# A change to a kernel

A Trainium2 kernel in raw Bass. Each change is traced through the code before it is run; then its result is given, and at the end why.

## The inputs

From the reference program:

~~~python
D_MODEL = 1024
BATCH = 1
SEQ = 512
DEPTH = 1
MOBA_HEADS = 8
MOBA_HEAD_DIM = 64
MOBA_BLOCK = 256
MOBA_TOPK = 3
MOBA_Q_CHUNK = 32
GLA_HEADS = 4
GLA_DK = D_MODEL // 2 // GLA_HEADS
GLA_DV = D_MODEL // GLA_HEADS
GLA_GATE_RANK = 16
GLA_GATE_TAU = 16.0
GLA_CHUNK = 64
T5_BUCKETS = 32
T5_MAX_DIST = 128
D_FF = 4 * D_MODEL
EPS = 1e-6
MOBA_WIDTH = MOBA_HEADS * MOBA_HEAD_DIM
GLA_K_WIDTH = GLA_HEADS * GLA_DK
GLA_V_WIDTH = GLA_HEADS * GLA_DV
IN_SPLIT_SIZES = (MOBA_WIDTH, MOBA_WIDTH, MOBA_WIDTH,
                  GLA_K_WIDTH, GLA_K_WIDTH, GLA_V_WIDTH, GLA_GATE_RANK, GLA_V_WIDTH,
                  D_MODEL, D_MODEL)
IN_SPLIT_POINTS = tuple(sum(IN_SPLIT_SIZES[:i + 1]) for i in range(len(IN_SPLIT_SIZES) - 1))
D_IN = sum(IN_SPLIT_SIZES)
DEPTH_2 = 2
FOX_HEADS = 8
FOX_HEAD_DIM = 64
FOX_WIDTH = FOX_HEADS * FOX_HEAD_DIM
RET_HEADS = 4
RET_HEAD_DIM = 128
RET_WIDTH = RET_HEADS * RET_HEAD_DIM
MIX_WIDTH = FOX_WIDTH + RET_WIDTH
D_FF_2 = 4 * D_MODEL
def setup_inputs(seed=0):
    out = dict(first_inputs(seed))
    for name, value in second_inputs(seed + 1).items():
        if name != "x":
            out[name + "_2"] = value
    return out
def setup_inputs(seed=0):
    import zlib
    import numpy as np
    out = dict(_drawn_inputs(seed))
    spreads = {}
    factors = {'moba_q_norm_g': 8.0,
     'moba_k_norm_g': 8.0,
     'gla_gate_bias': 3.581,
     'gla_out_norm_g': 3.25,
     'ret_gn_g_2': 8.0}
    for name, (base, spread) in spreads.items():
        noise = np.random.default_rng([zlib.crc32(name.encode()), seed]).standard_normal(out[name].shape)
        drawn = base * np.exp(spread * noise) if base else spread * noise
        out[name] = jnp.asarray(drawn.astype(out[name].dtype))
    for name, factor in factors.items():
        out[name] = (out[name] * factor).astype(out[name].dtype)
    return out
~~~

## The kernel

This version passes the check below. Parts that the changes do not touch are left out, as marked.

~~~python
from contextlib import ExitStack
import numpy as np
import concourse.bass as bass
from concourse import mybir
F32 = mybir.dt.float32
F32R = mybir.dt.float32r
BF16 = mybir.dt.bfloat16
U32 = mybir.dt.uint32
ALU = mybir.AluOpType
ACT = mybir.ActivationFunctionType
AX = mybir.AxisListType
KB = 1024
# ... lines 13 to 15 left out
V_G1, V_G2, V_MQ, V_MK, V_GB, V_GO, V_LN1G, V_LN1B, V_LN2G, V_LN2B, V_RG, V_BF, V_T5, V_END = (
# ... lines 17 to 54 left out
    def op(self, fn, *waits, sem=None, inc=1, signal=True):
        need = {}
        for s, v in flat(waits):
            if v > self.seen.get(s, 0):
                need[s] = max(need.get(s, 0), v)
        self.seen.update(need)
        s = (sem or self.sem) if signal else None
        if s:
            s.n += inc
        self.ops.append((list(need.items()), fn, s, inc))
        return (s, s.n) if s else None
# ... lines 66 to 72 left out
def build(nc, xT, w_in, gate_up, w_bm, w_bg, w_out, w_up, w_down, w_in2, w_out2, w_ff1, w_ff2,
          consts, params, out, vrev, cneg):
    ctx = ExitStack()
    with ctx:
# ... lines 77 to 81 left out
        PE, V, A, G, SP = (Queue(sem(n)) for n in ("s_pe", "s_dve", "s_act", "s_pool", "s_sp"))
# ... lines 83 to 96 left out
        onec = at("onec", g0 + 1.5, [128, 128])
# ... lines 98 to 105 left out
        accq = at("accq", g0 + 9, [128, S])
        g0 -= 1
        H = at("H", g0 + 12, [128, 8, S])
# ... lines 109 to 112 left out
        banks = [ctx.enter_context(nc.psum_tensor(f"ps{i}", [128, 512], F32)) for i in range(8)]
        free = [None] * 8
        def done(*queues):
            return [(q.sem, q.sem.n) for q in queues]
# ... lines 117 to 178 left out
        state = {"slab": 0, "prep": 0, "use": 0, "bank": 0, "ahead": 3}
        ring_free = [0, 1, 2, 3]
        def load_slab():
# ... lines 182 to 185 left out
            for part, (v, nk, ncol, o) in enumerate(slabs[n]):
# ... lines 187 to 189 left out
                st_landed[n, part] = SP.op(lambda e, dst=dst, v=v: e.dma_start(dst, v), st_free[n % 2],
                                           sem=s_first if n == 0 and part else s_st[n % 2], inc=16)
# ... lines 192 to 202 left out
        def release(i, t):
            w_free[slot[i]] = t
            if slot[i] < 4 or state["ahead"] > 3:
                ring_free.append(slot[i])
        def prepare():
            i = state["prep"]
            if i == len(pieces) or not ring_free:
                return
            state["prep"] += 1
            u = slot[i] = ring_free.pop(0)
            n, part, (k0, k1, c0, c1), last = pieces[i]
            _, nk, ncol, o = slabs[n][part]
            src = stage[n % 2][:, o:o + nk * ncol].rearrange("p (k c) -> p k c", k=nk)[:, k0:k1, c0:c1]
            size = (k1 - k0) * (c1 - c0)
            m = c1 - c0
            if m <= 16:
                both = wh[u][:, 0:8 * (32 + m)].rearrange("p (k c) -> p k c", k=8)
                hi, lo = both[:, :, 0:m], both[:, :, 32:32 + m]
            else:
                hi, lo = (w[u][:, 0:size].rearrange("p (k c) -> p k c", k=k1 - k0) for w in (wh, wl))
            t_hi = A.op(lambda e: e.activation(hi, src, ACT.Copy), st_landed[n, part], w_free[u], sem=s_whi)
            t_lo = V.op(lambda e: e.tensor_tensor(lo, src, hi.bitcast(F32), ALU.subtract),
                          st_landed[n, part], t_hi, w_free[u], sem=s_wlo)
            if m <= 16:
                t_lo = [t_lo, V.op(lambda e: e.memset(both[:, :, m:32].bitcast(F32), 0.0), w_free[u], sem=s_wlo)]
            w_tok[i] = (both if m <= 16 else hi, lo, t_hi, t_lo)
            if last:
                st_free[n % 2] = [t_hi, t_lo]
                load_slab()
        def piece(ahead=None, more=0):
            i = state["use"]
            state["use"] += 1
            most = max(state["prep"] + 1 + (i + 1) % 2, i + 1) + more
            while state["prep"] < min(i + (ahead or state["ahead"]) + more, len(pieces), most) and ring_free:
                prepare()
            return i, w_tok[i]
# ... lines 239 to 241 left out
        P, Q = Act(Phi, Plo), Act(Qhi, Qlo)
        def product(o, w, k, c, x, kx, first, last, *waits, tok=slice(0, S), t_x=None):
            hi, lo, t_hi, t_lo = w
            PE.op(lambda e: e.matmul(o, hi[:, k, c], x.hi[:, kx, tok], start=first, stop=False),
                  t_hi, t_x or x.t[kx], list(waits), signal=False)
            PE.op(lambda e: e.matmul(o, hi[:, k, c], x.lo[:, kx, tok], start=False, stop=False), signal=False)
            return PE.op(lambda e: e.matmul(o, lo[:, k, c], x.hi[:, kx, tok], start=False, stop=last),
                         t_lo, sem=s_wpe, signal=last)
        def next_bank():
            b = state["bank"] % 4
            state["bank"] += 1
            return b
        def gemm(x, nk, evac, more=0):
            i, w = piece(more=more)
            width = w[0].shape[2]
            for c0 in range(0, width, 128):
                m = min(128, width - c0)
                b = next_bank()
                o = banks[b][0:m, :]
                for k in range(nk):
                    t = product(o, w, k, slice(c0, c0 + m), x, k, k == 0, k == nk - 1, free[b] if k == 0 else None)
                    tick()
                free[b] = evac(o, t)
            x.free = t
            release(i, t)
# ... lines 267 to 282 left out
        def gemm_pair(x, evac0, evac1, order=range(8), between=None):
            two = [(piece(), next_bank()) for _ in range(2)]
# ... lines 285 to 335 left out
        pending = []
# ... lines 337 to 361 left out
        def split(x, k, src, t_src, sc=None, after=None):
            hi, lo = x.hi[:, k, :], x.lo[:, k, :]
# ... lines 364 to 378 left out
        t_x = []
# ... lines 380 to 403 left out
        for k in range(8):
# ... lines 405 to 407 left out
            t_s = A.op(lambda e, k=k: e.activation(sq[k % 2][:, :], H[:, k, :], ACT.Square), t_x[k // 2], sq_free[k % 2])
# ... lines 409 to 449 left out
        def t5_bias():
# ... lines 451 to 458 left out
            return G.op(lambda e: e.dma_start(vrev.rearrange("h (a b) c -> (h a) b c", b=8), many), t, sem=s_c[8], inc=16)
        s_E = [sem(f"s_E{i}") for i in range(2)]
        t_E, E_free = {}, {}
        def load_E(h, *waits):
            src = bass.AP(tensor=vrev.tensor, offset=vrev.offset + 127 + h * 128 * 640, ap=[[639, 128], [1, S]])
            t_E[h] = G.op(lambda e: e.dma_start(Eb[h % 2][:, :], src), list(waits), sem=s_E[h % 2], inc=16)
# ... lines 465 to 471 left out
        class Heads:
# ... lines 473 to 484 left out
            def queries(self, j, src, t, sc, *waits):
                wait = [self.room(j), list(waits)]
                ts = []
                for h in (2 * j, 2 * j + 1):
                    qs, r, other = self.tiles(h)[0], hp(h), hp(h + 1)
                    hi, x = qs[r, :], src[r, :]
                    t1 = A.op(lambda e, hi=hi, x=x: e.activation(hi, x, ACT.Copy, scale=sc), t, wait)
# ... lines 492 to 496 left out
            def keys(self, j, src, t, *waits):
                wait = [self.room(j), list(waits)]
                ts = []
                for h in (2 * j, 2 * j + 1):
                    _, kh, kl = self.tiles(h)
                    r, other, s = hp(h), hp(h + 1), s_dup[j % 2][h % 2]
                    hi, lo, x = kh[r, :], kl[r, :], src[r, :]
                    t1 = A.op(lambda e, hi=hi, x=x: e.activation(hi, x, ACT.Copy), t, wait)
                    t2 = V.op(lambda e, hi=hi, lo=lo, x=x: e.tensor_tensor(lo, x, hi.bitcast(F32), ALU.subtract), t1, t)
                    G.op(lambda e, hi=hi, kh=kh, other=other: e.dma_start(kh[other, :], hi), t1, wait, sem=s, inc=16)
                    t3 = G.op(lambda e, lo=lo, kl=kl, other=other: e.dma_start(kl[other, :], lo), t2, wait, sem=s, inc=16)
# ... lines 508 to 542 left out
        def softmax_heads(heads, vv, t_v, bias_of, finished):
# ... lines 544 to 548 left out
            def scores(n):
# ... lines 550 to 553 left out
                bias, t_b = biases[n]
# ... lines 555 to 578 left out
            def turn(n):
# ... lines 580 to 586 left out
                hi, lo = (x[:, i:4 * i + 1:3, :] for x in (hi_T, lo_T))
# ... lines 588 to 633 left out
        def split_values(vv, b, o, t, sc, *waits):
            o8 = o.rearrange("p (h d) -> p h d", h=8)
            hi, lo = vv[:, b, :, 0:64], vv[:, b, :, 64:128]
            t1 = A.op(lambda e: e.activation(hi, o8, ACT.Copy, scale=sc), t, list(waits))
# ... lines 638 to 640 left out
        def both_halves(dst, o, t, *waits):
            t1 = A.op(lambda e: e.activation(dst, o[64:128, :], ACT.Copy), t, list(waits))
# ... lines 643 to 648 left out
        def ev_val(m):
            def ev(o, t):
                t1 = V.op(lambda e: e.tensor_tensor(val[m % 2][:, :], o, rB[:, :], ALU.mult),
                          t, t_rB, t_xread, val_free[m % 2])
                after_ticks(2, lambda: qk_square(moba, m, t1))
                return t1
            return ev
        gemm_pair(P, ev_val(0), ev_val(1), between=first_scale)
# ... lines 657 to 679 left out
        def ev_gqk(j):
            def ev(o, t):
                t_gqk[j] = to_sb(gqk[:, j, :], t_rB)(o, t)
                return t_gqk[j]
            return ev
        for ev in (ev_val(2), ev_val(3), ev_gqk(0), ev_gqk(1), ev_val(4), ev_val(5), ev_gqk(2), ev_gqk(3),
                   ev_gqk(4), ev_val(6), ev_val(7), ev_gqk(5), ev_gqk(6), ev_gqk(7)):
            gemm(P, 8, ev)
        t_gv = []
        for half in range(2):
# ... lines 690 to 722 left out
        def gates(hd):
# ... lines 724 to 727 left out
            bias = prm[:, V_GB + hd:V_GB + hd + 1]
# ... lines 729 to 736 left out
            half = bass.AP(tensor=b16[:, :].tensor, offset=0, ap=[[S, 128], [128, 4], [1, 64]])
            end = bass.AP(tensor=b16[:, :].tensor, offset=63, ap=[[S, 128], [128, 4], [0, 64]])
            to = tm1[:, :].rearrange("p (n a c) -> p n a c", a=2, c=64)
            t_x = V.op(lambda e: e.tensor_tensor(to[:, :, 0, :], half, end, ALU.subtract), t_b)
            t_x = V.op(lambda e: e.tensor_copy(to[:, :, 1, :], b16[:, :].rearrange("p (n a c) -> p n a c", a=2, c=64)[:, :, 1, :]),
# ... lines 742 to 753 left out
        def gla():
# ... lines 755 to 760 left out
            for hd in range(4):
# ... lines 762 to 782 left out
                for n in range(3):
# ... lines 784 to 788 left out
                    if n:
                        t = V.op(lambda e, n=n, b=b: e.tensor_tensor(Sst[:, 4 + n, :], Sst[:, n, :], banks[b][:, 0:256],
                                                                     ALU.add), t, t_T[n], rd["T"])
                        free[b] = t
                        src = Sst[:, 4 + n, :]
                    t_T[n + 1] = A.op(lambda e, n=n, src=src, ge=ge: e.activation(Sst[:, n + 1, :], src, ACT.Copy,
                                                                           scale=ge[:, n:n + 1]), t, t_ge, rd["T"])
# ... lines 796 to 825 left out
                t = V.op(lambda e: e.tensor_tensor(sq[0][:, :], sq[0][:, :], sq[1][:, :], ALU.add), t_sq)
# ... lines 827 to 831 left out
                t = A.op(lambda e: e.activation(tB[:, :], banks[5][:, :], ACT.Ln, bias=epsc), tp, rb_free[0])
                free[5] = t
                t = A.op(lambda e: e.activation(sq[0][:, :], tB[:, :], ACT.Exp, scale=-0.5), t)
                rb_free[0] = t
                for vh in range(2):
                    o = on[:, 2 * hd + vh, :]
                    t2 = V.op(lambda e, o=o, vh=vh: e.scalar_tensor_tensor(
                        out=o, in0=o, scalar=prm[:, V_GO + vh:V_GO + vh + 1], in1=sq[0][:, :],
                        op0=ALU.mult, op1=ALU.mult), t)
# ... lines 841 to 845 left out
        for j in range(8):
            def ev(o, t, j=j):
                t_go[j] = V.op(lambda e: e.tensor_tensor(go[:, j, :], o, rB[:, :], ALU.mult), t, t_rB, t_moba)
                return t_go[j]
            gemm(P, 8, ev)
        for j in range(8):
            def ev(o, t, j=j):
                t_gm[j] = V.op(lambda e: e.tensor_tensor(gm[:, j, :], o, rB[:, :], ALU.mult), t, t_rB, t_moba)
                return t_gm[j]
            gemm(P, 8, ev)
# ... lines 856 to 858 left out
        def gate_output(j):
            s = sq[j % 2]
            t = A.op(lambda e: e.activation(s[:, :], go[:, j, :], ACT.Sigmoid), t_go[j], sq_free[j % 2])
            t = V.op(lambda e: e.tensor_tensor(s[:, :], go[:, j, :], s[:, :], ALU.mult), t)
            t = V.op(lambda e: e.tensor_tensor(go[:, j, :], on[:, j, :], s[:, :], ALU.mult), t, t_on)
# ... lines 864 to 867 left out
        t_gla = done(PE, V, A)
# ... lines 869 to 873 left out
        for j in range(8):
            def ev(o, t, j=j):
                t_gg[j] = V.op(lambda e: e.tensor_tensor(gh[:, j, :], o, rB[:, :], ALU.mult), t, t_gla)
                return t_gg[j]
            gemm(P, 8, ev)
        finish_background()
        background.append(spaced([lambda j=j: sigmoid_of(gh, j, t_gg) for j in range(8)], 1))
        background.append(spaced([lambda j=j: split(P, j, go[:, j, :], t_go[j]) for j in range(8)], 2))
        xr = at("xr", g0 + 60, [128, 8, S])
        t_x = SP.op(lambda e: e.dma_start(xr[:, :, :], xv),
                    done(PE, V, A), sem=s_c[10], inc=16)
        jj = [0]
        def ev_bm(o, t):
            j = jj[0]
            jj[0] += 1
            t_gm[j] = V.op(lambda e: e.tensor_tensor(gm[:, j, :], o, gm[:, j, :], ALU.mult), t, t_gm[j])
            return t_gm[j]
        for _ in range(4):
            gemm(Q, 4, ev_bm)
        finish_background()
        for j in range(8):
            def ev(o, t, j=j):
                t1 = V.op(lambda e: e.tensor_tensor(gh[:, j, :], o, gh[:, j, :], ALU.mult), t, t_gg[j])
                t2 = V.op(lambda e: e.tensor_tensor(gh[:, j, :], gh[:, j, :], gm[:, j, :], ALU.add), t1, t_gm[j])
                t_gg[j] = t2
                return t1
            gemm(P, 8, ev)
            split(Q, j, gh[:, j, :], t_gg[j])
        t_h = [None] * 8
        t_acc = None
        for j in range(8):
            def ev(o, t, j=j):
                t_h[j] = V.op(lambda e: e.tensor_tensor(H[:, j, :], o, xr[:, j, :], ALU.add), t, t_x, Q.t[j])
                return t_h[j]
            gemm(Q, 8, ev)
            split(P, j, H[:, j, :], t_h[j], prm[:, V_G2 + j:V_G2 + j + 1])
            s = sq[j % 2]
            t_s = A.op(lambda e, j=j, s=s: e.activation(s[:, :], H[:, j, :], ACT.Square), t_h[j], sq_free[j % 2])
            if j == 0:
                t_acc = V.op(lambda e: e.tensor_copy(accq[:, :], sq[0][:, :]), t_s, done(PE))
            else:
                t_acc = V.op(lambda e, s=s: e.tensor_tensor(accq[:, :], accq[:, :], s[:, :], ALU.add), t_s, t_acc)
# ... lines 916 to 918 left out
        def hidden(scale_tok=None):
            t_start = done(PE, V, A)
            rl_free, f_free = [t_start, t_start], [t_start, t_start]
            def up(j, o, t):
                r, f = rl[j % 2], fq2[j % 2]
                if scale_tok is None:
                    t_r = A.op(lambda e: e.activation(r[:, :], o, ACT.Relu), t, rl_free[j % 2])
                else:
                    t_r = V.op(lambda e: e.scalar_tensor_tensor(out=r[:, :], in0=o, scalar=0.0, in1=rB[:, :],
                                                                op0=ALU.max, op1=ALU.mult),
                               t, scale_tok, rl_free[j % 2])
                t = A.op(lambda e: e.activation(f[:, :], r[:, :], ACT.Square), t_r, f_free[j % 2])
                rl_free[j % 2] = t
                f_free[j % 2] = split(Q, j, f[:, :], t)
                return t_r
            return up
        def ff(up, first, begun, whole):
            for g in range(4):
                for j in range(begun if g == 0 else 0, 8):
                    gemm(P, 8, lambda o, t, j=j: up(j, o, t))
                for j in range(whole if g == 3 else 8):
                    def ev(o, t, j=j, g=g):
                        if first and g == 0:
                            t_h[j] = V.op(lambda e: e.scalar_tensor_tensor(
                                out=H[:, j, :], in0=H[:, j, :], scalar=first, in1=o, op0=ALU.mult, op1=ALU.add),
                                t, t_h[j])
                        else:
                            t_h[j] = V.op(lambda e: e.tensor_tensor(H[:, j, :], H[:, j, :], o, ALU.add), t, t_h[j])
                        return t_h[j]
                    if g == 3 and j == 0 and whole == 6:
                        narrow()
                    gemm(Q, 8, ev, more=int(g == 3 and whole == 5 and j == 4))
                    if g == 3:
                        yield j
        up1 = hidden(t_rB)
        widen(done(PE, V, A))
        gemm_pair(P, lambda o, t: up1(0, o, t), lambda o, t: up1(1, o, t), between=lambda: rms_scale(t_acc, done(V)))
        for j in ff(up1, None, 2, 6):
            split(P, j, H[:, j, :], t_h[j])
        for j in (6, 7):
            def ev(o, t, j=j):
                t_h[j] = V.op(lambda e: e.tensor_tensor(H[:, j, :], H[:, j, :], o, ALU.add), t, t_h[j])
                return t_h[j]
            gemm(Q, 8, ev)
            split(P, j, H[:, j, :], t_h[j])
        alpha = float(4 ** 0.25)
        d8 = at("d8", g0 + 36, [128, 8, S])
        acc2 = at("acc2", g0 + 70, [128, S])
# ... lines 967 to 969 left out
        halves = (slice(0, 256), slice(256, 512))
        class Norm:
            def __init__(self):
                self.start = done(PE, V, A)
                self.acc = self.acc2 = self.t_c = None
                self.pending, self.n, self.d = [], 0, [self.start] * 8
            def tile(self, j):
                if j == 0:
                    self.acc = V.op(lambda e: e.tensor_copy(accq[:, :], H[:, 0, :]), t_h[0], self.start)
                else:
                    self.acc = V.op(lambda e: e.tensor_tensor(accq[:, :], accq[:, :], H[:, j, :], ALU.add),
                                    t_h[j], self.acc)
# ... lines 982 to 984 left out
                for k in {2: (0,), 3: (1, 2), 4: (3, 4)}.get(j, ()):
                    self.deviate(k, slice(0, S))
            def centre(self):
                t = PE.op(lambda e: e.matmul(banks[4][:, :], onec[:, :], accq[:, :], start=True, stop=True),
                          self.acc, free[4])
                self.t_c = free[4] = A.op(lambda e: e.activation(cB[:, :], banks[4][:, :], ACT.Copy, scale=4.0),
                                          t, self.start)
                self.acc = [self.acc, t]
            def deviate(self, k, sl):
                t = V.op(lambda e: e.tensor_tensor(d8[:, k, sl], H[:, k, sl], cB[:, sl], ALU.subtract),
                         t_h[k], self.t_c, self.start)
                if k == 0:
                    self.acc2 = A.op(lambda e: e.activation(acc2[:, sl], d8[:, k, sl], ACT.Square), t, self.start)
                    self.d[k] = self.acc2
                    return
                s = sq[k % 2]
                t = A.op(lambda e: e.activation(s[:, sl], d8[:, k, sl], ACT.Square), t, sq_free[k % 2])
                self.d[k] = [self.d[k], t]
                self.pending.append((k, sl, s, t))
                if len(self.pending) > 1:
                    self.add()
            def add(self):
                while self.pending:
                    k, sl, s, t = self.pending.pop(0)
# ... lines 1009 to 1026 stand in the diff
            def minus(self, *ks):
                sl = self.sl
# ... lines 1029 to 1038 stand in the diff
                self.r = A.op(lambda e: e.activation(rB[:, sl], tB[:, sl], ACT.Exp, scale=-0.5), t, n.start)
            def times(self, *ks):
                sl = self.sl
                for k in ks:
# ... lines 1043 to 1058 stand in the diff
            low = [next_bank() for _ in range(3)]
            high = [next_bank(), 6, 7]
            A_, B_ = (Half(norm, sl, vg, vb, nxt is not None) for sl in halves)
            def part(p, hf, ks, then=True):
                sl, (i, w), b = halves[hf], tail[p], (low, high)[hf][p]
                for k in ks:
                    t = product(banks[b][:, sl], w, k, slice(0, 128), Q, k, k == 0, k == 7, free[b], tok=sl)
                if ks[-1] != 7:
                    return
                j = 5 + p
                if scale:
                    t1 = V.op(lambda e: e.scalar_tensor_tensor(out=H[:, j, sl], in0=H[:, j, sl], scalar=scale,
                                                               in1=banks[b][:, sl], op0=ALU.mult, op1=ALU.add),
                              t, t_h[j])
                else:
                    t1 = V.op(lambda e: e.tensor_tensor(H[:, j, sl], H[:, j, sl], banks[b][:, sl], ALU.add),
                              t, t_h[j])
                t_h[j] = [t_h[j], t1]
                free[b] = t1
# ... lines 1078 to 1153 stand in the diff
        PT = [at(f"x_PT{i}", g0 + 40 + 6.5 * i, [128, 13, 128], F32R) for i in range(2)]
        Cb = [at(f"x_Cb{i}", g0 + 16 + 2 * i, [128, S]) for i in range(2)]
        bi = [at(f"x_bi{i}", g0 + 20 + 2 * i, [128, S]) for i in range(2)]
        yf = at("x_yf", g0 + 24, [128, S])
        rb = at(f"x_rb", g0 + 26, [128, S])
        zf, lsg, lsb, one8 = (at(f"x_z{i}", g0 + 40 + 2 * i, [8, S])[:, :] for i in range(4))
        rqk = at(f"x_rqk", g0 + 82, [128, 6, S])
        rqk2 = at(f"x_rqk2", 96 + 8 + 4, [128, 2, S])
        rv = at(f"x_rv", 80 + 8, [128, 4, S])
        tab = at(f"x_tab", 96 + 8, [128, 2, S])
        cs = at(f"x_cs", g0 + 94, [8, S])
        dec = at(f"x_dec", g0 + 28, [128, 3, S])
        IT = at(f"x_IT", g0 + 36, [128, 4, S])
        rg = at(f"x_rg", g0 + 44, [128, 4, S])
        yr = at(f"x_yr", g0 + 52, [128, 4, S])
        sg = at(f"x_sg", g0 + 60, [128, 4, S])
        wk = at(f"x_wk", g0 + 68, [128, S])
        sums = at("x_sums", g0 + 96, [128, 4, 4])
        parked = bass.AP(tensor=vrev.tensor, offset=vrev.offset, ap=[[S, 128], [128 * S, 8], [1, S]])
        def decay(h):
            return dec[:, h - 1, :] if h else accq[:, :]
        for L in range(2):
            t_ph = done(V, A, PE)
            s_l = [sem(f"s_L{L}_{i}") for i in range(5)]
            s_cb = [sem(f"s_cb{L}_{i}") for i in range(2)]
            fox = Heads(fring)
            def ev_fq(j):
                return lambda o, t: fox.queries(j, o, t, 0.125, t_ph)
            def ev_fk(j):
                return lambda o, t: fox.keys(j, o, t, t_ph)
# ... lines 1184 to 1193 stand in the diff
            t_dec0 = SP.op(lambda e: e.dma_start(accq[:, :], consts[:, C_DEC:C_DEC + S]), done(PE, V), sem=s_l[3], inc=16)
            box = []
            def ev_fl(o, t, L=L):
                t3, t2 = log_sigmoid(o, prm[0:8, V_BF + L:V_BF + L + 1], 8, t, t_ph, t_ph, lsg, lsb)
                box.append(t3)
                return t2
            ev_fl(zf, gemm_thin(P, zf, t_ph))
            t1 = V.op(lambda e: e.memset(one8, 1.0), t_ph)
            t_c = V.op(lambda e: e.tensor_tensor_scan(cs[:, :], one8, lsg, 0.0, ALU.mult, ALU.add), t1, box[0])
            t1 = V.op(lambda e: e.tensor_scalar(lsb, cs[:, :], -1.0, None, ALU.mult), t_c)
            t_cn = G.op(lambda e, L=L: e.dma_start(cneg[L], lsb), t1, sem=s_l[1], inc=16)
            t_fv = [None] * 4
            def ev_fv(b, o, t):
                t_fv[b] = split_values(fvv, b, o, t, 1.0, t_ph)
                return t_fv[b]
            t_cq = []
            def query_sums():
                for i in range(4):
                    t1 = PE.op(lambda e, i=i: e.transpose(banks[6][:, 8 * i:8 * i + 8], cs[:, 128 * i:128 * i + 128],
                                                          ident[0:8, 0:8]), t_c, free[6])
                t_cq.append(V.op(lambda e: e.tensor_copy(stat[:, 96:128], banks[6][:, 0:32]), t1))
                free[6] = t_cq[0]
            pS_free[:], PT_free[:] = [t_park, t_park, t_ph, t_ph], [[t_cn, t_c, t_ph]]
# ... lines 1217 to 1219 left out
            def load_cb(h, L=L):
                src = cneg[L][h:h + 1, :]
                t_Cb[h] = G.op(lambda e: e.dma_start(Cb[h % 2][:, :], bass.AP(
                    tensor=src.tensor, offset=src.offset, ap=[[0, 128], [1, S]])),
                    t_cn, cb_read[h - 2] if h >= 2 else t_park, sem=s_cb[h % 2], inc=16)
            def fox_bias(h, i):
# ... lines 1226 to 1229 left out
                t = G.op(lambda e: e.tensor_scalar(bi[n % 2][:, 0:w], Cb[h % 2][:, 0:w],
                                                   stat[:, 96 + 8 * i + h:97 + 8 * i + h], None, ALU.add),
# ... lines 1232 to 1234 left out
                t = G.op(lambda e: e.tensor_tensor(bi[n % 2][:, w - 128:w], bi[n % 2][:, w - 128:w], maskf[:, :], ALU.add),
# ... lines 1236 to 1253 left out
            gemm_tok(P, ev_fv)
# ... lines 1255 to 1259 left out
            def ev_r(j):
                def ev(o, t):
                    sc, box, t12 = 1.0 if j < 4 else float(128 ** -0.5), [OWED], []
                    def first_half():
                        t12.append(V.op(lambda e: e.scalar_tensor_tensor(
                            out=rdst(j), in0=o, scalar=sc, in1=tab[:, 0, :], op0=ALU.mult, op1=ALU.mult),
                            t, t_tab, t_ph, Q.free))
                        t12.append(V.op(lambda e: e.scalar_tensor_tensor(
                            out=rb[0:64, :], in0=o[64:128, :], scalar=sc, in1=tab[64:128, 1, :],
                            op0=ALU.mult, op1=ALU.mult), r_free[0]))
                    def second_half():
                        t3 = V.op(lambda e: e.scalar_tensor_tensor(
                            out=rb[64:128, :], in0=o[0:64, :], scalar=sc, in1=tab[0:64, 1, :],
                            op0=ALU.mult, op1=ALU.mult), r_free[0])
                        t_r[j] = r_free[0] = V.op(lambda e: e.tensor_tensor(rdst(j), rdst(j), rb[:, :], ALU.add), t12, t3)
                        box[0] = t3
                    chores.extend((first_half, second_half))
                    return box
                return ev
            for ev in (ev_r(0), ev_fq(2), ev_fk(2), ev_r(1), ev_r(2), ev_fq(3), ev_fk(3),
                       ev_r(3), ev_r(4), ev_r(5), ev_r(6), ev_r(7)):
                gemm(P, 8, ev)
            t_rv = [None] * 4
            def ev_rv(b, o, t):
                t1 = V.op(lambda e: e.tensor_reduce(sums[:, b, :], o.rearrange("p (h d) -> p h d", h=4), AX.X, ALU.add), t)
                total = bass.AP(tensor=sums[:, :, :].tensor, offset=4 * b, ap=[[16, 128], [1, 4], [0, 128]])
                t_rv[b] = V.op(lambda e: e.scalar_tensor_tensor(
                    out=rv[:, b, :].rearrange("p (h d) -> p h d", h=4), in0=total, scalar=-1.0 / 128,
                    in1=o.rearrange("p (h d) -> p h d", h=4), op0=ALU.mult, op1=ALU.add), t1, Q.free)
                return t_rv[b]
            t_fox, t_dec = [], [t_dec0]
            def attention_over():
                t_fox.extend([Q.t[3], PT_free, pS_free, free[4:8], bias_read, yf_free])
                t_h[:] = [SP.op(lambda e: e.dma_start(H[:, :, :], parked), t_fox, r_free, sem=s_l[4], inc=16)] * 8
# ... lines 1294 to 1297 left out
            def normed(h, t_o):
                t = A.op(lambda e: e.activation(wk[:, :], yr[:, h, :], ACT.Square), t_o, t_fox, t_y[h - 1] if h else None)
                t = PE.op(lambda e: e.matmul(banks[7][:, :], ones[:, :], wk[:, :], start=True, stop=True), t, free[7])
                t = A.op(lambda e: e.activation(wk[:, :], banks[7][:, :], ACT.Ln, bias=eps5, scale=1.0 / 128), t)
                free[7] = t
                yield
                t = A.op(lambda e: e.activation(wk[:, :], wk[:, :], ACT.Exp, scale=-0.5), t)
                gain = prm[:, V_RG + 4 * L + h:V_RG + 4 * L + h + 1]
                t_y[h] = V.op(lambda e: e.scalar_tensor_tensor(
                    out=yr[:, h, :], in0=yr[:, h, :], scalar=gain, in1=wk[:, :], op0=ALU.mult, op1=ALU.mult), t, t_o)
            def retention():
                attention_over()
                it_free, norm = t_fox, iter(())
                for h in range(4):
                    t_it = []
                    for j in range(4):
# ... lines 1314 to 1318 left out
                        t = V.op(lambda e, h=h, j=j, b=b, w=w: e.tensor_tensor(
                            IT[:, j, 0:w], banks[b][:, 0:w], decay(h)[:, 0:w], ALU.mult), t, t_dec[h], it_free)
                        free[b] = t
                        t_it.append(t)
                        if j % 2:
                            next(norm, None)
                            yield
                    next(norm, None)
                    yield
                    while None in t_rv:
# ... lines 1329 to 1335 left out
                    t_o = A.op(lambda e, h=h: e.activation(yr[:, h, :], banks[6][:, :], ACT.Copy), t, t_fox)
                    free[6] = t_o
                    norm = normed(h, t_o)
                    yield
                for _ in norm:
# ... lines 1341 to 1343 left out
            gemm_tok(P, ev_rv)
            while not t_fox:
# ... lines 1346 to 1348 left out
            def gate():
                for j in range(4):
                    if j not in gated and t_y[j] and t_rg[j]:
                        gated.append(j)
                        t_y[j] = V.op(lambda e, j=j: e.tensor_tensor(yr[:, j, :], yr[:, j, :], rg[:, j, :], ALU.mult),
                                      t_y[j], t_rg[j])
            for j in range(4):
                def ev(o, t, j=j):
                    t_rg[j] = A.op(lambda e: e.activation(rg[:, j, :], o, ACT.Copy), t, t_fox)
                    return t_rg[j]
                gemm(P, 8, ev)
# ... lines 1360 to 1362 left out
            t_ret = done(PE, V)
            t_s = [A.op(lambda e, j=j: e.activation(sg[:, j, :], rg[:, j, :], ACT.Sigmoid), t_rg[j], t_fox)
                   for j in range(4)]
            t_s = [V.op(lambda e, j=j: e.tensor_tensor(sg[:, j, :], sg[:, j, :], yr[:, j, :], ALU.mult), t_s[j], t_y[j])
                   for j in range(4)]
            for j in range(4):
                split(Q, 4 + j, sg[:, j, :], t_s[j], after=t_ret)
            A.op(lambda e: e.preload_act_table_set("natural_log_exp_and_others"), signal=False)
            def ev_out(j):
                def ev(o, t):
                    t_h[j] = V.op(lambda e: e.scalar_tensor_tensor(out=H[:, j, :], in0=H[:, j, :], scalar=alpha, in1=o,
                                                                   op0=ALU.mult, op1=ALU.add), t, t_h[j])
                    return t_h[j]
                return ev
            widen(done(PE, V, A))
            gemm_pair(Q, ev_out(0), ev_out(1))
            sq_free[:] = [done(PE, V), done(PE, V)]
            norm = Norm()
            norm.tile(0)
            norm.tile(1)
            for j in range(2, 5):
                gemm(Q, 8, ev_out(j), more=int(j == 4))
# ... lines 1385 to 1393 stand in the diff
                norm.tile(j)
        s_out = sem("s_out")
        ov = out.rearrange("(k p) t -> p k t", p=128)
        def out_half(hf, fin, k=None):
            ks = (0, 4) if k is None else (k - 1,) if k % 2 else ()
            n = 4 if k is None else 2
            for k0 in ks:
                SP.op(lambda e, k0=k0: e.dma_start(ov[:, k0:k0 + n, halves[hf]], H[:, k0:k0 + n, halves[hf]]),
                      [fin[j] for j in range(k0, k0 + n)], sem=s_out, inc=16)
        last_three(norm, None, V_LN2G + 8, V_LN2B + 8, None, out_half)
        assert state["use"] == len(pieces)
        block = ctx.enter_context(nc.Block())
        @block.sync
        def _(e):
            SP.run(e)
            e.wait_ge(s_out.h, s_out.n)
        @block.gpsimd
        def _(e):
            G.run(e)
        @block.scalar
        def _(e):
            A.run(e)
        @block.vector
        def _(e):
            V.run(e)
        @block.tensor
        def _(e):
            PE.run(e)
def kernel(**inputs):
# ... lines 1423 to 1437 left out
    for at, name in ((V_LN1G, "ln1_g_2"), (V_LN1B, "ln1_b_2"), (V_LN2G, "ln2_g_2"), (V_LN2B, "ln2_b_2")):
# ... lines 1439 to 1461 left out
~~~

## The check

Each version is built for the chip and then run in the instruction-level simulator with its race detector on. The run must end, and the outputs must be finite and agree with the reference within bounds. A version can fail by a data race, a semaphore race, a deadlock, NaN or inf, wrong values, a read of memory that it has not written, or a refusal by the build. The simulator fills memory that was never written with NaN and refuses most reads of bytes that still belong to an earlier tile.

## Change 1, to the kernel above

~~~diff
--- before.py
+++ after.py
@@ -1009,18 +1009,22 @@
                     self.acc2 = V.op(lambda e, sl=sl, s=s: e.tensor_tensor(acc2[:, sl], acc2[:, sl], s[:, sl], ALU.add),
                                      t, self.acc2)
                     sq_free[k % 2] = self.acc2
-            def late(self, j, sl):
-                self.acc = V.op(lambda e: e.tensor_tensor(accq[:, sl], accq[:, sl], H[:, j, sl], ALU.add),
-                                t_h[j], self.acc)
+            def late(self, j, sl, summed=True):
+                if summed:
+                    self.acc = V.op(lambda e: e.tensor_tensor(accq[:, sl], accq[:, sl], H[:, j, sl], ALU.add),
+                                    t_h[j], self.acc)
                 self.deviate(j, sl)
         class Half:
             def __init__(self, norm, sl, vg, vb, keep):
                 self.n, self.sl, self.vg, self.vb, self.keep = norm, sl, vg, vb, keep
                 self.y, self.fin, self.sub = {}, {}, {}
-            def mean(self):
+            def mean(self, rest=None):
                 sl, n = self.sl, self.n
-                t = PE.op(lambda e: e.matmul(banks[4][:, sl], onec[:, :], accq[:, sl], start=True, stop=True),
+                t = PE.op(lambda e: e.matmul(banks[4][:, sl], onec[:, :], accq[:, sl], start=True, stop=rest is None),
                           n.acc, free[4])
+                if rest is not None:
+                    t = PE.op(lambda e: e.matmul(banks[4][:, sl], onec[:, :], H[:, rest, sl], start=False, stop=True),
+                              t_h[rest])
                 self.t_m = free[4] = A.op(lambda e: e.activation(muB[:, sl], banks[4][:, sl], ACT.Copy), t, n.start)
                 t = V.op(lambda e: e.tensor_tensor(qB[:, sl], muB[:, sl], cB[:, sl], ALU.subtract), self.t_m, n.start)
                 self.q = A.op(lambda e: e.activation(qB[:, sl], qB[:, sl], ACT.Square), t)
@@ -1029,10 +1033,13 @@
                 for k in ks:
                     self.y[k] = V.op(lambda e, k=k: e.tensor_tensor(d8[:, k, sl], H[:, k, sl], muB[:, sl], ALU.subtract),
                                      self.t_m, t_h[k], self.n.d[k])
-            def scale(self):
+            def scale(self, rest=False):
                 sl, n = self.sl, self.n
-                t = PE.op(lambda e: e.matmul(banks[5][:, sl], onec[:, :], acc2[:, sl], start=True, stop=True),
+                t = PE.op(lambda e: e.matmul(banks[5][:, sl], onec[:, :], acc2[:, sl], start=True, stop=not rest),
                           n.acc2, free[5])
+                while rest and n.pending:
+                    _, _, s, t_s = n.pending.pop()
+                    t = PE.op(lambda e, s=s: e.matmul(banks[5][:, sl], onec[:, :], s[:, sl], start=False, stop=True), t_s)
                 t = V.op(lambda e: e.tensor_tensor(qB[:, sl], banks[5][:, sl], qB[:, sl], ALU.subtract), t, self.q)
                 free[5] = t
                 t = A.op(lambda e: e.activation(tB[:, sl], qB[:, sl], ACT.Ln, bias=eps5), t, rb_free[0])
@@ -1043,16 +1050,20 @@
                     t = V.op(lambda e, k=k: e.tensor_tensor(d8[:, k, sl], d8[:, k, sl], rB[:, sl], ALU.mult),
                              self.r, self.y[k])
                     g, b = (prm[:, v + k:v + k + 1] for v in (self.vg, self.vb))
-                    self.fin[k] = A.op(lambda e, k=k, g=g, b=b: e.activation(H[:, k, sl], d8[:, k, sl], ACT.Identity,
-                                                                             bias=b, scale=g), t)
                     if self.keep:
-                        self.sub[k] = A.op(lambda e, k=k: e.activation(P.hi[:, k, sl], H[:, k, sl], ACT.Copy),
-                                           self.fin[k], P.free)
+                        self.sub[k] = A.op(lambda e, k=k, g=g, b=b: e.activation(
+                            P.hi[:, k, sl], d8[:, k, sl], ACT.Identity, bias=b, scale=g), t, P.free)
+                    if self.keep or k in (2, 5):
+                        self.fin[k] = G.op(lambda e, k=k, g=g, b=b: e.tensor_scalar(
+                            H[:, k, sl], d8[:, k, sl], g, b, ALU.mult, ALU.add), t, self.y[k])
+                    else:
+                        self.fin[k] = A.op(lambda e, k=k, g=g, b=b: e.activation(
+                            H[:, k, sl], d8[:, k, sl], ACT.Identity, bias=b, scale=g), t, self.y[k])
             def lows(self, *ks):
                 sl = self.sl
                 for k in ks if self.keep else ():
                     t = V.op(lambda e, k=k: e.tensor_tensor(P.lo[:, k, sl], H[:, k, sl], P.hi[:, k, sl].bitcast(F32),
-                                                            ALU.subtract), self.sub[k])
+                                                            ALU.subtract), self.sub[k], self.fin[k], P.free)
                     self.sub[k] = [self.sub[k], t]
         def last_three(norm, scale, vg, vb, nxt, out_half=None, last_wide=False):
             tail = [piece(1) for _ in range(3)]
@@ -1078,76 +1089,95 @@
                 if hf:
                     Q.free = t
                     release(i, t)
-                norm.late(j, sl)
+                norm.late(j, sl, then)
             part(0, 0, range(8))
             part(1, 0, range(8))
-            while nxt and state["prep"] < state["use"] + 3:
+            while nxt and state["prep"] < state["use"] + 4:
                 prepare()
             if last_wide:
                 narrow()
             part(2, 0, range(8))
             norm.add()
-            part(0, 1, range(3))
+            part(0, 1, range(8))
             A_.mean()
             A_.minus(0, 1, 2, 3)
-            part(0, 1, (3, 4))
+            part(1, 1, range(4))
             A_.scale()
             A_.minus(4, 5, 6, 7)
-            part(0, 1, (5, 6, 7))
+            part(1, 1, range(4, 8))
             A_.times(0, 1)
-            A_.lows(0)
-            part(1, 1, range(8))
-            for k in range(2, 5):
-                A_.times(k)
-                A_.lows(k - 1)
-            part(2, 1, range(8))
-            norm.add()
             if nxt:
-                two = [(piece(1), next_bank()) for _ in range(3)]
+                A_.lows(0)
+                A_.times(2)
+                A_.lows(1)
+                A_.times(3)
+                part(2, 1, range(8))
+                norm.add()
+                A_.lows(2)
+                A_.times(4)
+                A_.lows(3)
+            else:
+                norm.add()
+                A_.times(2, 3, 4)
+                part(2, 1, range(8), False)
+                A_.times(5, 6)
+                B_.mean(7)
+                B_.minus(0)
+                B_.scale(True)
+                B_.minus(1, 2, 3, 4, 5, 6, 7)
+                A_.times(7)
+                out_half(0, A_.fin)
+                B_.times(0)
+                for k in range(1, 8):
+                    B_.times(k)
+                    out_half(1, B_.fin, k)
+                return
+            four = [(piece(1), next_bank()) for _ in range(4)]
+            def step(half, k, i, w, b):
+                return product(banks[b][:, half.sl], w, k, slice(0, 128), P, k, k == 0, k == 7, free[b],
+                               tok=half.sl, t_x=half.sub[k])
             def head(half, ks):
-                for k in ks if nxt else ():
-                    for (i, w), b in two:
-                        t = product(banks[b][:, half.sl], w, k, slice(0, 128), P, k, k == 0, k == 7, free[b],
-                                    tok=half.sl, t_x=half.sub[k])
-                        if k == 7 and half is B_:
-                            P.free = t
-                            release(i, t)
-                return t if nxt else None
+                for k in ks:
+                    for (i, w), b in four:
+                        step(half, k, i, w, b)
             head(A_, (0, 1))
             B_.mean()
             A_.times(5)
             A_.lows(4)
-            B_.minus(0, 1)
+            B_.minus(0, 1, 2)
             head(A_, (2, 3))
             B_.scale()
             A_.times(6)
             A_.lows(5)
-            B_.minus(2, 3, 4)
+            B_.minus(3, 4)
             A_.times(7)
-            A_.lows(6, 7)
-            head(A_, (4, 5, 6, 7))
-            if not nxt:
-                out_half(0, A_.fin)
+            A_.lows(6)
+            head(A_, (4, 5))
             B_.minus(5, 6, 7)
+            A_.lows(7)
             B_.times(0)
+            head(A_, (6, 7))
             for k in range(1, 8):
                 B_.times(k)
                 B_.lows(k - 1)
-                if nxt is None:
-                    out_half(1, B_.fin, k)
+                if k in (3, 5):
+                    prepare()
             B_.lows(7)
-            if nxt:
-                prepare()
-                prepare()
             for k in range(8):
                 t_h[k] = [A_.fin[k], B_.fin[k]]
-                P.t[k] = [A_.sub.get(k), B_.sub.get(k)]
+                P.t[k] = [A_.sub[k], B_.sub[k]]
             rb_free[0] = B_.r
             sq_free[:] = [norm.acc2, norm.acc2]
-            if nxt:
-                t = head(B_, range(8))
-                for (_, b), ev in zip(two, nxt):
+            head(B_, range(4))
+            for ((i, w), b), ev in zip(four, nxt):
+                for k in range(4, 8):
+                    t = step(B_, k, i, w, b)
+                P.free = t
+                release(i, t)
+                if not last_wide:
                     free[b] = ev(banks[b][:, :], t)
+            for ((i, w), b), ev in zip(four, nxt if last_wide else ()):
+                free[b] = ev(banks[b][:, :], t)
         fring = [pair_ring("f0", g0 + 54), pair_ring("f1", g0 + 28)]
         fvv = at("x_fvv", g0 + 66, [128, 4, 8, 128], F32R)
         pS = [at(f"x_pS{i}", g0 + 12 + 2 * i, [128, S]) for i in range(2)] + [rB, tB]
@@ -1184,10 +1214,10 @@
             if L == 0:
                 gemm_pair(P, ev_fq(0), ev_fk(0))
                 gemm(P, 8, ev_fq(1))
+                gemm(P, 8, ev_fk(1))
             else:
-                last_three(norm, None, V_LN2G, V_LN2B, (ev_fq(0), ev_fk(0), ev_fq(1)), last_wide=True)
-                t_ph = done(V, A, PE)
-            gemm(P, 8, ev_fk(1))
+                last_three(norm, None, V_LN2G, V_LN2B, (ev_fq(0), ev_fk(0), ev_fq(1), ev_fk(1)), last_wide=True)
+                t_ph = done(V, A, PE, G)
             t_park = SP.op(lambda e: e.dma_start(parked, H[:, :, :]), t_h, sem=s_l[4], inc=16)
             t_tab = SP.op(lambda e: e.dma_start(tab[:, :, :], consts[:, C_COS:C_COS + 1024].rearrange(
                 "p (a t) -> p a t", a=2)), Q.free, sem=s_l[0], inc=16)
@@ -1385,9 +1415,9 @@
                 norm.tile(j)
             up = hidden()
             last_three(norm, alpha, V_LN1G + 8 * L, V_LN1B + 8 * L,
-                       [lambda o, t, j=j: up(j, o, t) for j in range(3)])
+                       [lambda o, t, j=j: up(j, o, t) for j in range(4)])
             norm = None
-            for j in ff(up, alpha, 3, 5):
+            for j in ff(up, alpha, 4, 5):
                 if norm is None:
                     sq_free[:] = [done(PE, V), done(PE, V)]
                     norm = Norm()
~~~

### Trace

**Step 1. Hunks in order.**
- `late` gains `summed`; with False it skips the `accq` add.
- `Half.mean(rest)` adds a second matmul into bank 4 that reads `H[:, rest, sl]`.
- `Half.scale(rest)` adds a matmul into bank 5 that reads a pending `sq` tile.
- `times` writes `P.hi` from `d8` on A, and H on G or A. `lows` also waits on `fin` and `P.free`.
- `last_three`: prefetch of 4 pieces, new order of `part` calls, an early-return path for `nxt=None`, four heads on four banks, evacuation inside the loop unless `last_wide`.
- Second phase: `ev_fk(1)` moves into `last_three`; `t_ph` gains G.
- `up` starts with j = 0..3, so `ff` begins at 4.

**Step 2. Bank 4, `rest`.** Only `B_.mean(7)` passes it. Was `accq` missing exactly H[7]? `part(2, 1, range(8), False)` has p=2, j=5+2=7, and `late(7, sl, False)` skips the add. Tile 6 entered `accq` in `part(1,1,range(4,8))`. The first matmul has `start=True, stop=False`, the second `start=False`, so over the same columns the second adds, as the PSUM page of the Trainium skill states for set bits. The start clears the bits of the whole bank, including the A columns, but A's value was read under `free[4]`. The H read waits on `t_h[rest]`, which holds the V evacuation `t1`. Both operands are fp32. Closed.

**Step 3. Bank 5, pending.** What is in `pending` at `B_.scale(True)`? After `norm.add()` before `part(0,1)` it is empty. `late(5,B)` gives [5]; `late(6,B)` gives [5,6] and `len > 1` flushes both. The explicit `norm.add()` finds nothing. `late(7,B)` gives [7]. `acc2` is therefore tiles 0 to 6, and one pop adds `sq[1][:, 256:512]` with `stop=True`, waiting on `t_s`. Its last earlier user, tile 5, set `sq_free[1]` on flush. The sum is complete and counted once. No later code reuses `sq` on this path.

`A_.scale()` runs while [5B] is pending, yet `n.acc2` already covers all of half A. `rest=False` leaves that list alone.

**Step 4. Pool write of H.** `G.op(... tensor_scalar(H[:, k, sl], d8[:, k, sl], g, b, ALU.mult, ALU.add), t, self.y[k])` has SBUF operands only and two fp32 [128,1] scalars, which is legal where GpSimd may not touch PSUM. RAW on `d8`: `t` is the V multiply. WAR on H: V's `minus` is `self.y[k]`; `H[:,7,B]`, read by PE in `B_.mean(7)`, is ordered through matmul, muB copy `t_m`, `y[7]`, `t`. WAW against the V evacuation of H goes through `t_h[k]` in `minus`.

`lows` reads H and `P.hi`, with waits `self.sub[k], self.fin[k], P.free`. Both writers are covered. The value of lo is H minus the rounded hi, so hi+lo restores H even if Pool rounds differently from ScalarE.

**Step 5. Later writers of `d8`, given that several `done(...)` lists omit G.** `Norm.start = done(PE, V, A)`, `hidden`'s `t_start` and the old `t_ph` do not name G. Can a Pool read of `d8` still be open? Each head matmul waits `t_x=half.sub[k]`, which includes the V `lows` op, and that waited on `fin[k]`. A head's final matmul at k=7 of B thus follows all 16 Pool ops. Anything that follows that matmul is ordered. In the last call there is no later writer, and SP waits for `fin[j]`.

**Step 6. `ev_fk(1)` under the old `t_ph`.** `fring[1]` starts at `g0 + 28`; `d8` at `g0 + 36` may overlap it. `keys` writes kh on A waiting `t`, kl on V waiting `t1`, and the two DMAs wait `t1`/`t2`. With `last_wide`, the evacuation loop runs after all four pieces and passes the last `t`, so every weight read and, by step 5, every `d8` read is finished. Piece order fq0, fk0, fq1, fk1 is unchanged. `t_park` waits `t_h`, which are the `fin` tokens; the new `t_ph` names G too. Closed.

**Step 7. Four banks.** `low` takes b, b+1, b+2, `high[0]` b+3, and `four` takes all of 0..3 again. The fourth is `high[0]`, freed by the B evacuation of j=5. Every `step` passes `free[b]`. The A group of a bank ends at `head(A_, (6, 7))`, before `head(B_, range(4))` issues its `start=True`, so the whole-bank bit clear loses no open partial sum. Before that, `part(1,1)` is split 0–3 and 4–7 in bank 6, with only banks 4 and 5 touched by other groups between.

In the non-wide case `ev` reads bank i while PE works on bank i+1: different banks, no collision. `up(j)` writes `rl`, `fq2` and Q; `split(Q, j, ...)` follows a matmul later than the last Q read on PE. P is still being read but is not written by `up`.

**Step 8. Queue order.** Does A, V, G or PE wait on something issued behind it? `head(A_,(0,1))` needs lows 0, 1: issued. (2,3): lows 2, 3 issued. (4,5): lows 4 and 5 issued. (6,7): lows 6 and 7 issued, lows 7 just before. `B_.minus(5,6,7)` needs `B_.mean`, earlier on PE. B's lows 0..7 precede `head(B_)`. Of PE's work, `prepare()` at k=3 and 5 waits at most for `part(.,1)` matmuls, which stand earlier on PE. No cycle.

On the final path `out_half(0, A_.fin)` needs eight keys: times 0,1 then 2,3,4 then 5,6 then 7. Present. `out_half(1, ..., k)` sends pairs on odd k, both already set. `B_.minus(0)` precedes scale, the others follow; all precede their `times`.

**Step 9. Prefetch loop.** `while nxt and state["prep"] < state["use"] + 4: prepare()` does not test `ring_free`, and `prepare` returns without progress when the ring is empty. Three tail pieces are held then, so seven slots are needed; the old loop needed six. The ring is wide here (`widen(...)` before the output projection), but its slot count is in a left-out line. With six slots the builder would spin; with seven or more it goes through. After `narrow()` released slots below 4 return, so later pieces find room. This remains open, without printed evidence of a shortage.

**Step 10. Weighing.** No printed line leaves an access unordered or a sum wrong. The riskiest new access is the Pool read of `d8` and write of H under token lists without G; `self.sub[k], self.fin[k], P.free` in `lows` closes it, since the head matmuls wait on it. The residual doubt is the slot count of step 9, which would show as a hang. The forecast is that the version passes.

Verdict before the run: it passes the check (chance of passing: 80 in 100).

### Result

The version passed the check. It also gave the right result on a Trainium2 chip.

## Why change 1 passed

A near version read memory that it had not written, or went out of bounds:

~~~text
RuntimeError: Attempt to read data for sbuf tensor wxl0_60 (id: 17) accessed memory that's potentially conflicting with
  - f0qs1_142 (line 79, 
~~~

From that version to this one:

~~~diff
--- before.py
+++ after.py
@@ -1175,4 +1175,7 @@
                 P.free = t
                 release(i, t)
+                if not last_wide:
+                    free[b] = ev(banks[b][:, :], t)
+            for ((i, w), b), ev in zip(four, nxt if last_wide else ()):
                 free[b] = ev(banks[b][:, :], t)
         fring = [pair_ring("f0", g0 + 54), pair_ring("f1", g0 + 28)]
~~~

The easiest place to break is the point where an attention query tile takes over bytes of a weight tile. With `last_wide=True` the four evacuations are `ev_fq(0), ev_fk(0), ev_fq(1), ev_fk(1)`, and `ev_fq(0)` writes the query tiles of heads 0 and 1.

The near version called `free[b] = ev(banks[b][:, :], t)` inside the loop over the four pieces, as soon as one piece's matmuls were issued. PE still had the k = 4 to 7 steps of the later pieces to run. The message names a read of `wxl0` conflicting with `f0qs1`. That is likely a later piece's `lo` weights, read after `ev_fq(0)` had written head 1's query tile over them. The addresses of `wxl0` are not printed, so the overlap comes from the message.

Here `zip(four, nxt if last_wide else ())` runs only after all four pieces, and each evacuation waits on the last piece's `t`. The TensorE page states that matmuls complete in program order, so every weight read is over by then. When `last_wide` is false, evacuation stays in the loop and writes `up`'s tiles instead. The kernel before the change also evacuated only after `head(B_, range(8))`.

The trace in hindsight. Step 6 decided it: evacuation comes "after all four pieces and passes the last `t`", so every weight read is finished. It names only an overlap of `fring[1]` with `d8`; the near run shows that the weight ring also overlaps `f0qs1`.

Step 7 is false in one detail: "only banks 4 and 5 touched by other groups between". `A_.mean()` precedes `part(1, 1, range(4))`, so only bank 5, through `A_.scale()`, is touched between the two parts.

Step 9 rested on left-out lines. Its counts hold: three tail pieces plus four make seven slots, against six before. The result settles that doubt, since the build did not spin.

To carry over. When more pieces of work are taken before a phase boundary, check that the first write of the next phase's tiles waits for the last read of every weight piece whose bytes they reuse, and not merely for the piece being evacuated.
